# A change to a kernel

A Trainium2 kernel in raw Bass. Each change is traced through the code before it is run; then its result is given, and at the end why.

## The inputs

From the reference program:

~~~python
D_MODEL = 1024
BATCH = 1
SEQ = 512
DEPTH = 4
N_MIXERS = 3
HEAD_DIM = 64
N_HEADS = D_MODEL // HEAD_DIM
Q_BLOCK = 128
NSA_KV_GROUPS = 4
NSA_CMP_LEN = 32
NSA_CMP_STRIDE = 16
NSA_CMP_HIDDEN = 256
NSA_SEL_LEN = 64
NSA_TOP_N = 16
NSA_WINDOW = 512
NSA_IN_DIM = N_HEADS * HEAD_DIM + 6 * NSA_KV_GROUPS * HEAD_DIM + 3 * N_HEADS
SB_IN_DIM = 3 * N_HEADS * HEAD_DIM
SWA_KV_HEADS = 2
SWA_WINDOW = 128
SWA_IN_DIM = (N_HEADS + 2 * SWA_KV_HEADS) * HEAD_DIM
D_FF = 2816
CONV_WIDTH = 3
RMS_EPS = 1e-6
NEG_INF = -1e30
SEL_FORCE = 1e4
N_NSA_LAYERS = (DEPTH + 2) // 3
N_SB_LAYERS = (DEPTH + 1) // 3
N_SWA_LAYERS = DEPTH // 3
kernel_name = "hybrid_nsa_stickbreak_swasink_convffn"
_drawn_inputs = setup_inputs
def setup_inputs(seed: int = 0) -> dict:
    key = jax.random.key(seed)
    ks = jax.random.split(key, 20)
    f32 = jnp.float32
    hd = N_HEADS * HEAD_DIM
    def nrm(k, shape, fan_in):
        return jax.random.normal(k, shape, f32) * fan_in ** -0.5
    return {
        'x': jax.random.normal(ks[0], (BATCH, SEQ, D_MODEL), f32),
        'norm_g': 1.0 + 0.1 * jax.random.normal(ks[1], (DEPTH, 4, D_MODEL), f32),
        'nsa_w_in': nrm(ks[2], (N_NSA_LAYERS, D_MODEL, NSA_IN_DIM), D_MODEL),
        'nsa_cmp_pos': 0.1 * jax.random.normal(ks[3], (N_NSA_LAYERS, 2, NSA_CMP_LEN, HEAD_DIM), f32),
        'nsa_cmp_w1': nrm(ks[4], (N_NSA_LAYERS, 2, NSA_CMP_LEN * HEAD_DIM, NSA_CMP_HIDDEN), NSA_CMP_LEN * HEAD_DIM),
        'nsa_cmp_w2': nrm(ks[5], (N_NSA_LAYERS, 2, NSA_CMP_HIDDEN, HEAD_DIM), NSA_CMP_HIDDEN),
        'nsa_w_out': nrm(ks[6], (N_NSA_LAYERS, hd, D_MODEL), hd),
        'sb_w_in': nrm(ks[7], (N_SB_LAYERS, D_MODEL, SB_IN_DIM), D_MODEL),
        'sb_w_out': nrm(ks[8], (N_SB_LAYERS, hd, D_MODEL), hd),
        'swa_w_in': nrm(ks[9], (N_SWA_LAYERS, D_MODEL, SWA_IN_DIM), D_MODEL),
        'swa_sinks': 0.5 * jax.random.normal(ks[10], (N_SWA_LAYERS, N_HEADS), f32),
        'swa_w_out': nrm(ks[11], (N_SWA_LAYERS, hd, D_MODEL), hd),
        'ffn_w_up': nrm(ks[12], (DEPTH, D_MODEL, 2 * D_FF), D_MODEL),
        'ffn_conv_w': nrm(ks[13], (DEPTH, CONV_WIDTH, 2 * D_FF), CONV_WIDTH),
        'ffn_conv_b': 0.02 * jax.random.normal(ks[14], (DEPTH, 2 * D_FF), f32),
        'ffn_w_down': nrm(ks[15], (DEPTH, D_FF, D_MODEL), D_FF),
    }
def setup_inputs(seed=0):
    import zlib
    import numpy as np
    out = dict(_drawn_inputs(seed))
    spreads = {}
    factors = {}
    for name, (base, spread) in spreads.items():
        noise = np.random.default_rng([zlib.crc32(name.encode()), seed]).standard_normal(out[name].shape)
        drawn = base * np.exp(spread * noise) if base else spread * noise
        out[name] = jnp.asarray(drawn.astype(out[name].dtype))
    for name, factor in factors.items():
        out[name] = (out[name] * factor).astype(out[name].dtype)
    return out
~~~

## The kernel

This version passes the check below. Parts that the changes do not touch are left out, as marked.

~~~python
from contextlib import ExitStack
import numpy as np
import concourse.bass as bass
from concourse import mybir
F32 = mybir.dt.float32
F32R = mybir.dt.float32r
ALU = mybir.AluOpType
ACT = mybir.ActivationFunctionType
AX_X = mybir.AxisListType.X
P = 128
D = 1024
T = 512
DC = D // P
TC = T // P
DEPTH = 4
H = 16
DH = 64
G = 4
R = H // G
# ... lines 20 to 24 left out
NB = 32
EPS = 1e-6
SCALE = DH ** -0.5
LN_EXP = "natural_log_exp_and_others"
# ... lines 29 to 42 left out
class Marks:
    def __init__(self, sem, start=0):
        self.sem, self.n, self.off, self.first = sem, start, None, start
    def then(self, ins):
        ins.then_inc(self.sem, 1)
        self.n += 1
        return self.n if self.off is None else self.off + self.n
    def enter(self, i, per):
        self.off, self.first, self.per = i * per, self.n, per
# ... lines 52 to 63 left out
        for kind in kinds:
# ... lines 65 to 79 left out
def hybrid_layers(nc, ins, out, kinds=KIND):
    plan = Plan(kinds)
    base0 = (nc.sbuf_base + 63) // 64 * 64
    with ExitStack() as ctx:
        def sem(name):
            return ctx.enter_context(nc.semaphore(name))
        K = 1024
        A_ = 96 * K
        T_ = 184 * K
# ... lines 89 to 114 left out
        ident = Space(t_start + 16 * K + 256, small.end)("ident", [P, P], F32)
# ... lines 116 to 127 left out
        psum = ctx.enter_context(nc.psum_tensor("psum", [P, 8, 512], F32))
# ... lines 129 to 139 left out
        v_chain = sem("v_chain")
        s_chain = sem("s_chain")
# ... lines 142 to 166 left out
        for kind in kinds:
# ... lines 168 to 177 left out
        def load_unit(sp, src, u, i=None):
# ... lines 179 to 181 left out
        def load_units(sp, w, first, u0, count, done=0):
# ... lines 183 to 415 left out
        def act_ffn_panel(act, l, p, i, steps):
# ... lines 417 to 419 left out
            if 0 in steps:
                if i is None or p == 0:
                    act.wait_ge(conv_landed, 32 * (l + 1))
                for q in (0, 1, 2, 3):
# ... lines 424 to 426 left out
                    nc.scalar.activation(cv[:, o, :], xo[:, o, 2:T + 2], ACT.Identity, bias=conv_b[:, bass.ds(cc, 1)],
                                         scale=conv_w[:, 2, bass.ds(cc, 1)]).then_inc(tap_done, 1)
# ... lines 429 to 432 left out
            if 2 in steps:
                for a in range(2):
                    act.wait_ge(prod_done, n2 + (a + 1))
                    nc.scalar.activation(ah[:, bass.ds(col + a, 1), :], cv[:, 2 + a, :], ACT.Copy).then_inc(ah_done, 1)
        def dve_ffn_panel(dve, ch, l, p, i, steps):
# ... lines 438 to 441 left out
            if 0 in steps:
# ... lines 443 to 445 left out
                for q in range(4):
# ... lines 447 to 449 left out
                    nc.vector.tensor_tensor(xo[:, o, 2:T + 2], bank(pp, o), rb[:], ALU.mult).then_inc(xo_done, 1)
                dve.wait_ge(xo_done, n4 + 4)
                dve.sem_inc(evac_v, 1)
            for a in range(2):
                if 1 + a in steps:
# ... lines 455 to 460 left out
                    for o, m in zip((a, 2 + a), marks):
                        cc = col + (a + FC * (o // 2))
                        dve.wait_ge(v_chain, m)
                        nc.vector.scalar_tensor_tensor(
                            cv[:, o, :], xo[:, o, 0:T], conv_w[:, 0, bass.ds(cc, 1)], cv[:, o, :], ALU.mult, ALU.add).then_inc(conv_done, 1)
            if 3 in steps:
                for a in range(2):
                    dve.wait_ge(ah_done, n2 + (a + 1))
                    nc.vector.tensor_tensor(al[:, bass.ds(col + a, 1), :], cv[:, 2 + a, :],
                                            ah[:, bass.ds(col + a, 1), :].bitcast(F32), ALU.subtract).then_inc(a_ready, 1)
        def pool_ffn(pool, l):
            with pool.Fori(0, UP_PANELS) as i:
                for a in range(2):
                    pool.wait_ge(silu_done, i * 2 + (2 * UP_PANELS * l + a + 1))
                    pool.wait_ge(conv_done, i * 4 + (4 * UP_PANELS * l + 2 * a + 2))
                    nc.gpsimd.tensor_tensor(cv[:, 2 + a, :], cv[:, a, :], cv[:, 2 + a, :], ALU.mult).then_inc(prod_done, 1)
# ... lines 477 to 496 left out
        def split_hi8(act, u, i):
            act.wait_ge(raw_landed[u % RING], i * 32 + 16 * (u // RING + 1))
            act.wait_ge(units_done, i * 8 + (u - RING + 1))
            nc.scalar.activation(w_hi[:, u % RING, :], w_raw[:, u % RING, :], ACT.Copy).then_inc(hi_done, 1)
# ... lines 501 to 527 left out
        def tail(off, name, shape, dt=F32):
            return Space(t_start + 16 * K + 256 + 512 + off, small.end)(name, shape, dt)
# ... lines 530 to 557 left out
        w2v = ns("w2v", [P, 2, DH], F32)
# ... lines 559 to 578 left out
        hidv = hs("hidv", [P, 2, G, R, NB], F32)
        qs = Space(u2_at + 4 * K, u2_at + 8 * K)("qs", [P, 2, T], F32R)
        om = Space(u2_at, u2_at + 4 * K)("om", [P, 2, TC, DH], F32)
        sbs = Space(A_, T_)
        sq_t = sbs("sq_t", [P, DC, T], F32)
# ... lines 584 to 611 stand in the diff
        v_passed = sem("v_passed")
        g_passed = sem("g_passed")
        q_done = sem("q_done")
        glog_done = sem("glog_done")
        gate_turned = sem("gate_turned")
# ... lines 617 to 655 left out
        om_done = sem("om_done")
        oa_done = sem("oa_done")
        ott_done = sem("ott_done")
        oh_done = sem("oh_done")
        o_ready = sem("o_ready")
# ... lines 661 to 672 stand in the diff
            j = sum(x == kind for x in kinds[:l])
            first, w = MIX_UNITS[kind], ins[kind + "_in"]
            load_units(sp, w, first * j, u0, 4, 0 if l else AHEAD)
            if l:
                sp.wait_ge(units_done, plan.mix_u[l])
            if kind == "nsa":
                for dst, src in ((gw, "nsa_gw"), (w2k, "nsa_w2k"), (w2v, "nsa_w2v"), (pos, "nsa_pos")):
                    sp.dma_start(dst[:], ins[src][j]).then_inc(mix_landed, 16)
                for dst, src in ((dcm, "dcm"), (seen, "seen"), (dist, "dist"), (slopes, "slopes"), (sinks, "sinks")):
                    sp.dma_start(dst[:], ins[src]).then_inc(mix_landed, 16)
            elif kind == "swa":
# ... lines 684 to 691 stand in the diff
            nc.tensor.matmul(out, lh, rh, start=start, stop=False, **kw)
            nc.tensor.matmul(out, ll, rh, start=False, stop=False, **kw)
            return nc.tensor.matmul(out, lh, rl, start=False, stop=stop, **kw)
        def kv_panel(pe, p, us, js=range(4)):
            if 0 in js:
                panel_free(pe, p)
            for j in js:
# ... lines 699 to 702 left out
                for k in range(2):
# ... lines 704 to 707 left out
                    for t in range(TC):
                        tok = slice(t * P, (t + 1) * P)
                        mm = three(bank(p, 2 + t // 2)[:, 256 * (t % 2):256 * (t % 2) + 256], xh[:, c, tok], xl[:, c, tok],
                                   wh[:, k, 256:512], wl[:, k, 256:512], c == 0 and t % 2 == 0, c == DC - 1,
                                   skip_group_check=True)
                mm.then_inc(units_done, 1)
        def act_k(act, l, b, c0, n_o, rep=1):
            for o in range(n_o):
                act.wait_ge(kt_done, kc_before[l] + c0 + o + 1)
                for a in range(2):
                    g = 2 * o + a
                    src = ktmp[64 * a:64 * a + 64, b, o, :].unsqueeze(1).to_broadcast([64, rep, T])
                    for e in (a, 1 - a):
                        nc.scalar.activation(kh[b][64 * e:64 * e + 64, g * rep:(g + 1) * rep, :], src, ACT.Copy).then_inc(kh_done, 1)
        def dve_k_low(dve, ch, l, b, c0, n_o, rep=1):
            for o in range(n_o):
                dve.wait_ge(kh_done, 4 * (kc_before[l] + c0 + o + 1))
                m = None
                for a in range(2):
                    g = 2 * o + a
                    s_ = slice(64 * a, 64 * a + 64)
# ... lines 729 to 731 left out
                dve.wait_ge(v_chain, m)
                for a in range(2):
                    g = 2 * o + a
                    s_, d_ = slice(64 * a, 64 * a + 64), slice(64 * (1 - a), 64 * (1 - a) + 64)
# ... lines 736 to 738 left out
        def dve_q(dve, ch, l, half, p, u_end, scale, dst):
# ... lines 740 to 743 left out
            dve.wait_ge(v_chain, m)
            dve.sem_inc(evac_v, 1)
            dve.sem_inc(q_done, 1)
        def dve_k(dve, ch, l, b, p, u_end, n_o):
            dve.wait_ge(units_done, u_end)
            for o in range(n_o):
                nc.vector.tensor_tensor(ktmp[:, b, o, :], bank(p, o), rb[:], ALU.mult).then_inc(kt_done, 1)
        def act_v(act, ch, b, p, u_end):
# ... lines 752 to 755 left out
            act.wait_ge(s_chain, m)
            act.sem_inc(evac_s, 1)
            act.sem_inc(v_ready, 1)
# ... lines 759 to 771 left out
        def pe_attention(pe, l, kind):
# ... lines 773 to 775 left out
            def scores(it, s):
                w, s_ = s // n, s % n
                b, r, i, k0, nk = tl[s_]
                if i == TC - 1 and b == 0:
                    pe.wait_ge(qs_ready, it * R + (h0 + R * w + r + 1))
                if s >= 4:
                    pe.wait_ge(sm_done, it * n + (s0 + s - 3))
                lhs = qs[:, r % 2, i * P:(i + 1) * P]
                cols = slice(k0 * P, (k0 + nk) * P)
                out_ = psum[:, s % 4, 0:nk * P]
                kg = bass.ds(it + w, 1) if w or not isinstance(it, int) else slice(it, it + 1)
                nc.tensor.matmul(out_, lhs, kh[b][:, kg, cols].rearrange("p o t -> p (o t)"), start=True, stop=False)
                nc.tensor.matmul(out_, lhs, kl[b][:, kg, cols].rearrange("p o t -> p (o t)"), start=False, stop=True).then_inc(s_done, 1)
            def turn(it, more):
                def transposes(s):
                    b, r, i, k0, nk = tl[s]
                    pe.wait_ge(exp_done, it * n + (s0 + s + 1))
                    if s >= 2:
                        pe.wait_ge(ptv_done if s % 2 == 0 else pts_done, it * (n // 2) + (s0 // 2 + s // 2))
                    for j in range(nk):
                        mm = nc.tensor.transpose(psum[:, 4 + s % 2, j * P:(j + 1) * P], sp_[:, s % 4, j * P:(j + 1) * P], ident[:])
                    mm.then_inc(t_done, 1)
                def values(s):
                    b, r, i, k0, nk = tl[s]
                    pe.wait_ge(ptv_done if s % 2 == 0 else pts_done, it * (n // 2) + (s0 // 2 + s // 2 + 1))
                    job = s // 4
                    if i == TC - 1:
                        pe.wait_ge(om_done, it * (n // 4) + (OM_FREE + jobs_before[l] + job - 1))
                    for j in range(nk):
                        mm = nc.tensor.matmul(psum[:, 6 + job % 2, i * DH:(i + 1) * DH], pt[:, s % 2, j * P:(j + 1) * P],
                                              vt[b][:, k0 + j, bass.ds(it * DH, DH)], start=(j == 0), stop=(j == nk - 1),
                                              skip_group_check=True)
                    mm.then_inc(pv_done, 1)
# ... lines 809 to 820 left out
        def dve_attention(dve, ch, l, kind):
# ... lines 822 to 824 left out
            def queries(it, r):
                a = r % 2
                s_, d_ = slice(64 * a, 64 * a + 64), slice(64 * (1 - a), 64 * (1 - a) + 64)
                dve.wait_ge(qh_done, it * R + (h0 + r + 1))
                nc.vector.tensor_tensor(qs[d_, r % 2, :], qt[s_, bass.ds(it * 2 + r // 2, 1), :],
                                        qs[s_, r % 2, :].bitcast(F32), ALU.subtract).then_inc(qs_ready, 1)
            def biased(it, s):
# ... lines 832 to 839 left out
                bias = tb[:, r % 2, T - nk * P:T] if kind == "nsa" else tb[:, r % 2, 2 * P - nk * P:2 * P]
                c = 4 * job + i
                dve.sem_inc(v_passed, 1)
                x = nc.vector.tensor_tensor_reduce(out=sp_[:, s % 4, 0:nk * P], in0=psum[:, s % 4, 0:nk * P], in1=bias,
                                                   scale=1.0, scalar=3e38, op0=ALU.add, op1=ALU.min,
# ... lines 845 to 848 left out
            def lowest(it, s):
# ... lines 850 to 852 left out
                nc.vector.tensor_tensor(mins[:, c:c + 1], mins[:, c:c + 1],
                                        neg_sinks[:, bass.ds(it * R + (R * w + tl[s % n][1]), 1)], ALU.min).then_inc(mn_done, 1)
            def turn(it, more):
                def output(job, steps):
                    b, r = tl[4 * job][:2]
                    cs, rs = coef[:, job % 2, :], rsums[:, 4 * job:4 * job + 4]
                    if 0 in steps:
                        dve.wait_ge(exp_done, it * n + (s0 + 4 * job + 4))
                        if kind == "swa":
                            dve.wait_ge(es_done, it * (n // 4) + (job + 1))
                            mark[0] = ch.then(nc.vector.tensor_tensor(rs, rs, esink[:, job % 2, :], ALU.add))
                        else:
                            mark[0] = ch.then(nc.vector.tensor_scalar(rs, rs, 1e-30, None, ALU.max))
                    if 1 in steps:
                        dve.wait_ge(v_chain, mark[0])
                        mark[0] = ch.then(nc.vector.reciprocal(cs, rs))
                    if 2 in steps and kind == "nsa":
                        dve.wait_ge(v_chain, mark[0])
                        gate = gat[:, :, bass.ds(it * (R * 3) + (3 * r + 1 + b), 1)].rearrange("p t o -> p (t o)")
                        mark[0] = ch.then(nc.vector.tensor_tensor(cs, cs, gate, ALU.mult))
                    if 3 in steps:
                        dve.wait_ge(v_chain, mark[0])
                        dve.wait_ge(pv_done, it * n + (1 + s0 + 4 * job + 4))
                        bk = psum[:, 6 + job % 2, 0:TC * DH].rearrange("p (t d) -> p t d", d=DH)
                        bc = cs.unsqueeze(2).to_broadcast([P, TC, DH])
                        if kind == "nsa":
                            dve.wait_ge(oa_done, it * (n // 4) + (OM_FREE + oa0 + job - 1))
                            nc.vector.tensor_tensor(om[:, job % 2, :, :], bk, bc, ALU.mult).then_inc(om_done, 1)
                        else:
                            nc.vector.tensor_tensor(ot[:, :, bass.ds((it * R + r) * DH, DH)], bk, bc, ALU.mult).then_inc(om_done, 1)
# ... lines 883 to 915 left out
        def act_attention(act, l, kind):
# ... lines 917 to 920 left out
            def queries(it, r):
                a = r % 2
                s_ = slice(64 * a, 64 * a + 64)
# ... lines 924 to 926 left out
            def turn(it, more):
                def exps(s):
# ... lines 929 to 935 left out
                    nc.scalar.activation(sp_[:, s % 4, 0:nk * P], sp_[:, s % 4, 0:nk * P], ACT.Exp, scale=-1.0,
                                         bias=mins[:, c:c + 1], accum_out=rsums[:, c:c + 1]).then_inc(exp_done, 1)
                    if kind == "swa" and i == 0:
                        act.wait_ge(om_done, it * (n // 4) + (OM_FREE + j0 + job - 1))
                        nc.scalar.activation(esink[:, job % 2, :], mins[:, 4 * job:4 * job + 4], ACT.Exp, scale=1.0,
                                             bias=esink_bias(it, r)).then_inc(es_done, 1)
                def copy(s):
                    nk = tl[s][4]
                    act.wait_ge(t_done, it * n + (s0 + s + 1))
                    act.wait_ge(pv_done, it * n + (s0 + s))
                    nc.scalar.activation(pt[:, 1, 0:nk * P], psum[:, 5, 0:nk * P], ACT.Copy).then_inc(pts_done, 1)
# ... lines 947 to 961 left out
        def pool_attention(pool, l, kind):
# ... lines 963 to 972 left out
            def turn(it, more):
                def add(job):
                    b, r = tl[4 * job][:2]
                    dst = ot[:, :, bass.ds((it * R + r) * DH, DH)]
# ... lines 977 to 1121 left out
        qn_before = [sum({"nsa": 2, "sb": 4, "swa": 2}.get(x, 0) for x in kinds[:l]) for l in range(len(kinds))]
# ... lines 1123 to 1167 left out
        def dve_nsa(dve, ch, l):
# ... lines 1169 to 1179 left out
            for c in range(2):
                for o in range(2):
                    for a in range(2):
                        s_ = slice(64 * a, 64 * a + 64)
# ... lines 1184 to 1189 left out
            dve.wait_ge(mix_landed, 16 * small_before[l])
            for c in range(2):
                for g in range(G):
                    for half in range(2):
                        src = strided(u2, c, g, 8 * half)
                        pb = pos[:, c, 8 * half:8 * half + 8].unsqueeze(2).to_broadcast([P, 8, N_CMP])
                        m = ch.then(nc.vector.tensor_tensor(xcf[c][:, 8 * half:8 * half + 8, g, :], src, pb, ALU.add))
                dve.wait_ge(v_chain, m)
                dve.sem_inc(xcf_done, 1)
# ... lines 1199 to 1204 left out
            dve.sem_inc(evac_v, 1)
            dve.wait_ge(gate_sum, k + 1)
            nc.vector.tensor_tensor(glog[:], bank(p0 + 4, 3)[0:48, :], rb[0:48, :], ALU.mult).then_inc(glog_done, 1)
# ... lines 1208 to 1218 left out
            dve.wait_ge(v_chain, m)
            dve.sem_inc(hidv_done, 1)
# ... lines 1221 to 1223 left out
            for a in range(2):
                s_ = slice(64 * a, 64 * a + 64)
                nc.vector.tensor_copy(ck[s_, :, a, 0:N_CMP], bank(p0 + 4, 0)[s_, 0:NX].rearrange("p (g n) -> p g n", g=G))
            for r in range(R):
                s_ = slice(NB * r, NB * r + NB)
                z = nc.vector.tensor_copy(cvb[s_, :, r * DH:(r + 1) * DH], bank(p0 + 4, 1)[s_, 0:G * DH].rearrange("p (g d) -> p g d", g=G))
            m = ch.then(z)
            dve.wait_ge(v_chain, m)
            dve.sem_inc(evac_v, 1)
            dve.sem_inc(ckv_ready, 1)
# ... lines 1234 to 1242 left out
            for half in range(2):
# ... lines 1244 to 1247 left out
                dve.wait_ge(v_chain, m)
                dve.wait_ge(v_chain, ch.then(nc.vector.tensor_reduce(stat(0, half), v, AX_X, ALU.min)))
# ... lines 1250 to 1252 left out
            dve.sem_inc(evac_v, 1)
            for half in range(2):
                v = rows(half)
                dve.wait_ge(ce_done, 2 * k + half + 1)
                dve.wait_ge(v_chain, ch.then(nc.vector.tensor_reduce(stat(0, half), v, AX_X, ALU.add)))
                dve.wait_ge(v_chain, ch.then(nc.vector.tensor_scalar(stat(0, half), stat(0, half), 1e-30, None, ALU.max)))
                dve.wait_ge(v_chain, ch.then(nc.vector.reciprocal(stat(1, half), stat(0, half))))
                dve.wait_ge(v_chain, ch.then(nc.vector.tensor_tensor(stat(3, half), stat(1, half), stat(2, half), ALU.mult)))
                nc.vector.tensor_tensor(v, v, spread(3, half), ALU.mult).then_inc(cp_ready, 1)
# ... lines 1262 to 1273 left out
        def pool_nsa(pool, l):
            k = nsa_before[l]
            pool.wait_ge(mix_landed, 16 * small_before[l])
# ... lines 1277 to 1311 left out
        def act_swa(act, ch, l):
# ... lines 1313 to 1317 left out
            for t in range(TC):
                for g in range(SG):
                    src = bank(p0, 2)[:, t * P + g * DH:t * P + (g + 1) * DH]
                    m = ch.then(nc.scalar.activation(vt[0][:, t, g * P:(g + 1) * P].rearrange("p (e d) -> p e d", d=DH),
                                                     src.unsqueeze(1).to_broadcast([P, 2, DH]), ACT.Copy, scale=rt[:, t:t + 1]))
            act.wait_ge(s_chain, m)
            act.sem_inc(evac_s, 1)
            act.sem_inc(v_ready, 1)
            split_his(act, u0 + 3, 7)
            act.wait_ge(k_ready, kc_before[l] + 1)
            act.wait_ge(q_done, qn_before[l] + 2)
            act.wait_ge(mix_landed, 16 * small_before[l])
            act_attention(act, l, "swa")
            act_turn_o(act, l, plan.out_p[l])
            act_out(act, l)
        def dve_swa(dve, ch, l):
# ... lines 1334 to 1339 left out
            dve.sem_inc(evac_v, 1)
# ... lines 1341 to 1345 left out
            dve.wait_ge(mix_landed, 16 * small_before[l])
            dve.wait_ge(v_chain, ch.then(nc.vector.tensor_scalar(neg_sinks[:], sinks[:], -1.0, None, ALU.mult)))
            dve_attention(dve, ch, l, "swa")
            dve_turn_o(dve, l, plan.out_p[l])
            dve_out(dve, l)
        def pool_swa(pool, l):
# ... lines 1352 to 1361 stand in the diff
            pe_rsum(pe, n, p0 + 1, True)
            after_rsum(pe, p0 + 1, u0 + 4, n, True)
            for k in range(2, 4):
                x_panel(pe, p0 + k, u0 + 4 * k, n)
            for k in range(4, 6):
# ... lines 1367 to 1373 left out
                        for t in range(TC):
                            tok = slice(t * P, (t + 1) * P)
                            mm = three(bank(p0 + k, t), xh[:, c, tok], xl[:, c, tok], w_hi[:, u % RING, w_], w_lo[:, u % RING, w_],
                                       c == 0, c == DC - 1)
                    mm.then_inc(units_done, 1)
# ... lines 1379 to 1435 stand in the diff
            split_his(act, u0 + 1, 3)
            act_rb(act, ch, n, p0 + 1, True)
            split_his(act, u0 + 4, 17)
            for half in range(2):
                act.wait_ge(units_done, u0 + 20 + 4 * half)
                for t in range(TC):
                    m = ch.then(nc.scalar.activation(sv_t[:, t, 512 * half:512 * half + 512], bank(p0 + 4 + half, t), ACT.Copy,
                                                     scale=rt[:, t:t + 1]))
                act.wait_ge(s_chain, m)
                act.sem_inc(evac_s, 1)
# ... lines 1446 to 1471 stand in the diff
            n, u0, p0 = 2 * l, plan.mix_u[l], plan.mix_p[l]
            split_los(dve, u0 + 1, 3)
            dve.wait_ge(rb_done, n + 1)
            for k in range(4):
                split_lo(dve, u0 + 4 * k + 4 + AHEAD)
                dve_q(dve, ch, l, k % 2, p0 + k, u0 + 4 * k + 4, SCALE if k < 2 else 1.0, sq_t if k < 2 else sk_t)
                for j in range(5, 8):
# ... lines 1479 to 1528 stand in the diff
            {"nsa": act_nsa, "swa": act_swa, "sb": act_sb}[kind](act, ch, l)
# ... lines 1530 to 1536 stand in the diff
        @block.sync
        def _(sp):
            sp.dma_start(norm_g[:], ins["norm_g"]).then_inc(consts_landed, 16)
            sp.dma_start(ident[:], ins["ident"]).then_inc(consts_landed, 16)
            for k in range(DC // 2):
                sp.dma_start(h[:, 2 * k:2 * k + 2, :], ins["x"][:, 2 * k:2 * k + 2, :]).then_inc(x_landed[k], 16)
                if k < AHEAD:
                    load_unit(sp, ins[kinds[0] + "_in" if kinds[0] else "w_up"][k], k)
            for l, kind in enumerate(kinds):
                if l:
                    sp.wait_ge(conv_done, 4 * UP_PANELS * l)
                sp.dma_start(conv_w[:], ins["conv_w"][:, 3 * l:3 * l + 3, :]).then_inc(conv_landed, 16)
                sp.dma_start(conv_b[:], ins["conv_b"][:, l, :]).then_inc(conv_landed, 16)
                if kind:
                    sp_mixer(sp, l, kind)
                load_units(sp, ins["w_up"], UP_UNITS * l, plan.up_u[l], UP_UNITS, 0 if l or kind else AHEAD)
                load_units(sp, ins["w_down"], DOWN_UNITS * l, plan.down_u[l], DOWN_UNITS)
            last = per * len(kinds) - 1
            for c in range(DC):
                sp.wait_ge(h_done, 8 * last + c + 1)
                sp.dma_start(out[:, c, :], h[:, c, :]).then_inc(out_landed, 16)
            sp.wait_ge(out_landed, 16 * DC)
        @block.tensor
        def _(pe):
            pe.sem_inc(pv_done, 1)
            pe.wait_ge(ones_set, 1)
            for l, kind in enumerate(kinds):
# ... lines 1564 to 1567 left out
        def _(act):
            ch = Marks(s_chain)
            nc.scalar.preload_act_table_set(LN_EXP)
# ... lines 1571 to 1573 left out
            for l, kind in enumerate(kinds):
# ... lines 1575 to 1585 left out
        def _(dve):
            ch = Marks(v_chain)
            dve.sem_inc(om_done, OM_FREE)
# ... lines 1589 to 1600 left out
        def _(pool):
            ch = Marks(g_chain)
            pool.sem_inc(oa_done, OM_FREE)
# ... lines 1604 to 1618 left out
def layout(x, norm_g, nsa_w_in, nsa_cmp_pos, nsa_cmp_w1, nsa_cmp_w2, nsa_w_out, sb_w_in, sb_w_out,
# ... lines 1620 to 1628 left out
    a["nsa_in"] = np.zeros((len(w1) * 28, P, 1024), np.float32)
    for j, w in enumerate(nsa_w_in):
# ... lines 1631 to 1635 left out
    w2 = nsa_cmp_w2.reshape(-1, 2, 2, P, DH).transpose(1, 0, 3, 2, 4)
    a["nsa_w2k"] = np.concatenate([w2[0], w2[0]], axis=-1)
    a["nsa_w2v"] = w2[1]
    a["nsa_pos"] = nsa_cmp_pos.reshape(-1, 2, CMP_LEN // 2, P).transpose(0, 3, 1, 2)
    a["nsa_out"] = np.concatenate([units(w) for w in nsa_w_out])
    a["sb_in"] = np.concatenate([units(w) for w in sb_w_in])
    a["sb_out"] = np.concatenate([units(w) for w in sb_w_out])
    swa_kv = swa_w_in[:, :, 1024:].reshape(-1, 2, 4, P, 256).transpose(0, 1, 3, 2, 4).reshape(-1, 2, P, 1024)
    a["swa_in"] = np.concatenate([x for kv, w in zip(swa_kv, swa_w_in) for x in (kv, units(w[:, :1024]))])
    a["swa_out"] = np.concatenate([units(w) for w in swa_w_out])
    a["sinks"] = np.broadcast_to(swa_sinks[0], (P, H))
    a["w_down"] = np.concatenate([units(w) for w in ffn_w_down])
    return a
def constants():
    huge = 1e33
    p, j = np.arange(P)[:, None], np.arange(T)[None, :]
    a = {"ident": np.eye(P)}
    d = T - P + p - j
    a["dist"] = np.where(d >= 0, d, huge)
    j = j[:, :2 * P]
    d = P + p - j
    a["dist_w"] = np.where((d >= 0) & (d < P), d, huge)
    a["dist_w"] = np.concatenate([a["dist_w"], a["dist_w"]], axis=1)
    a["slopes"] = np.broadcast_to(2.0 ** (-8.0 * np.arange(1, H + 1) / H), (P, H))
    end = np.arange(N_CMP) * CMP_STRIDE + CMP_LEN - 1
    d = (np.arange(T).reshape(TC, P).T)[:, :, None] - end
# ... lines 1662 to 1670 stand in the diff
    from concourse.bass_utils import run_bass_kernel_spmd
    nc = bacc.Bacc("TRN2", target_bir_lowering=False, num_devices=1)
    arrays = layout(**{k: np.asarray(v) for k, v in inputs.items()})
    arrays.update(constants())
    arrays = {k: np.ascontiguousarray(v) for k, v in arrays.items()}
    ins = {k: nc.dram_tensor(k, v.shape, mybir.dt.from_np(v.dtype), kind="ExternalInput").ap() for k, v in arrays.items()}
    out = nc.dram_tensor("out", (P, DC, T), F32, kind="ExternalOutput").ap()
    hybrid_layers(nc, ins, out)
    r = run_bass_kernel_spmd(nc, [arrays], core_ids=[0])
    got = r.results[0]["out"]
    return np.ascontiguousarray(got.transpose(2, 1, 0).reshape(1, T, D))
~~~

## The check

Each version is built for the chip and then run in the instruction-level simulator with its race detector on. The run must end, and the outputs must be finite and agree with the reference within bounds. A version can fail by a data race, a semaphore race, a deadlock, NaN or inf, wrong values, a read of memory that it has not written, or a refusal by the build. The simulator fills memory that was never written with NaN and refuses most reads of bytes that still belong to an earlier tile.

## Change 1, to the kernel above

~~~diff
--- before.py
+++ after.py
@@ -584,28 +584,19 @@
         sk_t = sbs("sk_t", [P, DC, T], F32)
         sv_t = sbs("sv_t", [P, TC, D], F32)
         so_t = sbs("so_t", [P, TC, D], F32)
-        NT = 1280
-        sb_sp = sbs("sb_sp", [P, 2, NT], F32)
-        sb_w = sbs("sb_w", [P, 2, NT], F32)
-        sb_k = sbs("sb_k", [P, 2, T], F32)
         sb_t = Space(t_start, t_start + 16 * K + 256)
-        sb_l = sb_t("sb_l", [P, 2, NT], F32)
-        sb_q = sb_t("sb_q", [P, 2, T], F32)
-        later = sb_t("later", [P, 3, P], F32)
-        neg_tri = tail(0, "neg_tri", [P, P])
-        neg_mask = tail(512, "neg_mask", [P, P])
-        neg_ones = tail(1024, "neg_ones", [P, P])
-        ident_b = tail(1536, "ident_b", [P, P], mybir.dt.bfloat16)
-        mask_b = tail(1792, "mask_b", [P, P], mybir.dt.bfloat16)
-        zc_done = sem("zc_done")
+        keep = sb_t("keep", [P, 3, T], F32)
+        share = sb_t("share", [P, 3, T], F32)
+        wt = sb_t("wt", [P, 2, T], F32)
+        left = [sbs(f"left{x}", [P, T + 2], F32) for x in range(5)]
+        own = tail(0, "own", [P, T])
         z_done = sem("z_done")
-        l_done = sem("l_done")
-        later_done = sem("later_done")
-        sb_consts = sem("sb_consts")
-        sb_consts_part = sem("sb_consts_part")
-        spm_done = sem("spm_done")
-        c_done = sem("c_done")
+        keep_done = sem("keep_done")
+        share_done = sem("share_done")
+        left_set = sem("left_set")
         a_done = sem("a_done")
+        wt_turned = sem("wt_turned")
+        wt_done = sem("wt_done")
         spv_done = sem("spv_done")
         so_done = sem("so_done")
         mix_landed = sem("mix_landed")
@@ -661,12 +652,13 @@
         JOBS = {"nsa": 2 * H, "swa": H, "sb": 0, None: 0}
         jobs_before = [sum(JOBS[x] for x in kinds[:l]) for l in range(len(kinds) + 1)]
         sb_before = [sum(x == "sb" for x in kinds[:l]) for l in range(len(kinds))]
+        SB_TILES = 5 * H // 2
         nsa_before = [sum(x == "nsa" for x in kinds[:l]) for l in range(len(kinds))]
         heads_before = [H * sum(x in ("nsa", "swa") for x in kinds[:l]) for l in range(len(kinds))]
         kvs_before = [sum({"nsa": 2, "swa": 1}.get(x, 0) for x in kinds[:l]) for l in range(len(kinds))]
         kc_before = [sum({"nsa": 4, "swa": 1}.get(x, 0) for x in kinds[:l]) for l in range(len(kinds))]
         oa_before = [sum({"nsa": 2 * H}.get(x, 0) for x in kinds[:l]) for l in range(len(kinds))]
-        smalls = {"nsa": 9, "sb": 2, "swa": 3}
+        smalls = {"nsa": 9, "sb": 1, "swa": 3}
         small_before = [sum(smalls.get(x, 0) for x in kinds[:l + 1]) for l in range(len(kinds))]
         def sp_mixer(sp, l, kind):
             u0 = plan.mix_u[l]
@@ -684,8 +676,7 @@
                 for dst, src in ((dist, "dist_w"), (slopes, "slopes"), (sinks, "sinks")):
                     sp.dma_start(dst[:], ins[src]).then_inc(mix_landed, 16)
             else:
-                for dst, src in ((neg_tri, "neg_tri"), (neg_mask, "neg_mask")):
-                    sp.dma_start(dst[:], ins[src]).then_inc(mix_landed, 16)
+                sp.dma_start(own[:], ins["own"]).then_inc(mix_landed, 16)
             load_units(sp, w, first * j + 4, u0 + 4, first - 4)
             load_units(sp, ins[kind + "_out"], OUT_UNITS * j, plan.out_u[l], OUT_UNITS)
         def three(out, lh, ll, rh, rl, start, stop, **kw):
@@ -1352,10 +1343,10 @@
             pool.wait_ge(mix_landed, 16 * small_before[l])
             pool.wait_ge(q_done, qn_before[l] + 1)
             pool_attention(pool, l, "swa")
-        OFF = {0: 0, 1: 512, 3: 896, 2: 1024}
-        HT = H
-        def sb_banks(e):
-            return psum[:].rearrange("p b n -> p (b n)")[:, 1536 * (e % 2):1536 * (e % 2) + NT]
+        def sb_tile(s):
+            e = 2 * (s // 5)
+            return [[(e, 3, 0)], [(e, 2, 0), (e, 0, 3 * P)], [(e + 1, 3, 0)], [(e + 1, 2, 0), (e + 1, 0, 3 * P)],
+                    [(e, 1, 0), (e + 1, 1, 2 * P)]][s % 5]
         def pe_sb(pe, l):
             n, u0, p0 = 2 * l, plan.mix_u[l], plan.mix_p[l]
             first_panel(pe, p0, u0, n)
@@ -1379,57 +1370,42 @@
             panel_free(pe, p0 + 7)
             pe.wait_ge(v_ready, kvs_before[l] + 2)
             pe.wait_ge(mix_landed, 16 * small_before[l])
-            pe.wait_ge(sb_consts, sb_before[l] + 1)
-            for it in range(H // HT):
-                def scores(e):
-                    if e % 2 == 0:
-                        pe.wait_ge(zc_done, it * (HT // 2) + (e // 2 + 1))
-                    if e >= 2:
-                        pe.wait_ge(a_done, it * HT + (e - 1))
+            pe.wait_ge(q_done, qn_before[l] + 4)
+            n0 = SB_TILES * sb_before[l]
+            def scores(s):
+                if s >= 4:
+                    pe.wait_ge(share_done, n0 + s - 3)
+                for e, i, at_ in sb_tile(s):
                     s_ = slice(64 * (e % 2), 64 * (e % 2) + 64)
-                    Z = sb_banks(e)
-                    for j in range(TC):
-                        nc.tensor.matmul(Z[:, OFF[j]:OFF[j] + T - j * P], sb_k[s_, e // 2 % 2, j * P:(j + 1) * P],
-                                         sb_q[s_, e // 2 % 2, j * P:T], start=(j < TC - 1), stop=False, skip_group_check=True)
-                        mm = nc.tensor.matmul(Z[:, OFF[j]:OFF[j] + P], ident_b[:], mask_b[:], start=False, stop=True,
-                                              skip_group_check=True)
-                    mm.then_inc(z_done, 1)
-                def sums(e):
-                    pe.wait_ge(spm_done, it * HT + (e + 1))
-                    Z = sb_banks(e)
-                    for j in range(TC):
-                        nc.tensor.matmul(Z[:, OFF[j]:OFF[j] + T - j * P], neg_tri[:], sb_sp[:, e % 2, OFF[j]:OFF[j] + T - j * P],
-                                         start=False, stop=False, skip_group_check=True)
-                    for j in range(TC - 1):
-                        nc.tensor.matmul(Z[:, OFF[j] + P:OFF[j] + 2 * P], neg_ones[:], sb_sp[:, e % 2, OFF[j + 1]:OFF[j + 1] + P],
-                                         start=False, stop=(j == TC - 2), skip_group_check=True)
-                    pe.wait_ge(later_done, it * HT + (e + 1))
-                    nc.tensor.matmul(Z[:, OFF[1] + 2 * P:OFF[1] + 3 * P], neg_ones[:], later[:, 0, :], start=False, stop=True,
-                                     skip_group_check=True)
-                    mm = nc.tensor.matmul(Z[:, OFF[0] + 2 * P:OFF[0] + 4 * P], neg_ones[:], later[:, 1:3, :].rearrange("p a q -> p (a q)"),
-                                          start=False, stop=True, skip_group_check=True)
-                    mm.then_inc(c_done, 1)
-                def values(e):
-                    pe.wait_ge(a_done, it * HT + (e + 1))
-                    if e >= 2:
-                        pe.wait_ge(so_done, it * HT + (e - 1))
-                    for i in range(TC):
-                        for j in range(i + 1):
-                            o = OFF[j] + (i - j) * P
-                            mm = nc.tensor.matmul(psum[:, 6 + e % 2, i * DH:(i + 1) * DH], sb_w[:, e % 2, o:o + P],
-                                                  sv_t[:, j, bass.ds((it * HT + e) * DH, DH)], start=(j == 0), stop=(j == i),
-                                                  skip_group_check=True)
-                    mm.then_inc(spv_done, 1)
-                scores(0)
-                scores(1)
-                for e in range(HT):
-                    sums(e)
-                    if e:
-                        values(e - 1)
-                    if e + 2 < HT:
-                        scores(e + 2)
-                values(HT - 1)
-                pe.wait_ge(so_done, it * HT + HT)
+                    mm = nc.tensor.matmul(psum[:, s % 4, at_:at_ + (i + 1) * P], sq_t[s_, e // 2, i * P:(i + 1) * P],
+                                          sk_t[s_, e // 2, 0:(i + 1) * P], start=True, stop=True, skip_group_check=True)
+                mm.then_inc(z_done, 1)
+            def transposes(s):
+                pe.wait_ge(a_done, n0 + s + 1)
+                if s >= 2:
+                    pe.wait_ge(wt_done, n0 + s - 1)
+                for j in range(TC):
+                    mm = nc.tensor.transpose(psum[:, 4 + s % 2, j * P:(j + 1) * P], share[:, s % 3, j * P:(j + 1) * P], ident[:])
+                mm.then_inc(wt_turned, 1)
+            def values(s):
+                pe.wait_ge(wt_done, n0 + s + 1)
+                if s % 5 == 0 and s:
+                    pe.wait_ge(so_done, SB_TILES // 5 * sb_before[l] + s // 5)
+                for e, i, at_ in sb_tile(s):
+                    for j in range(i + 1):
+                        mm = nc.tensor.matmul(psum[:, 6 + e % 2, i * DH:(i + 1) * DH], wt[:, s % 2, at_ + j * P:at_ + (j + 1) * P],
+                                              sv_t[:, j, e * DH:(e + 1) * DH], start=(j == 0), stop=(j == i), skip_group_check=True)
+                mm.then_inc(spv_done, 1)
+            for s in range(4):
+                scores(s)
+            for s in range(SB_TILES):
+                transposes(s)
+                if s + 4 < SB_TILES:
+                    scores(s + 4)
+                if s:
+                    values(s - 1)
+            values(SB_TILES - 1)
+            pe.wait_ge(so_done, SB_TILES // 5 * (sb_before[l] + 1))
             pe_out(pe, l, so_t)
         def act_sb(act, ch, l):
             n, u0, p0 = 2 * l, plan.mix_u[l], plan.mix_p[l]
@@ -1446,26 +1422,34 @@
                 act.sem_inc(v_ready, 1)
                 if half == 0:
                     split_his(act, u0 + 21, 3)
-            for it in range(H // HT):
-                def logs(e):
-                    act.wait_ge(z_done, it * HT + (e + 1))
-                    if e >= 2:
-                        act.wait_ge(spm_done, it * HT + (e - 1))
-                    b = sb_l[:, e % 2, :]
-                    act.wait_ge(s_chain, ch.then(nc.scalar.activation(b, sb_banks(e), ACT.Abs)))
-                    act.wait_ge(s_chain, ch.then(nc.scalar.activation(b, b, ACT.Exp, scale=-1.0)))
-                    nc.scalar.activation(b, b, ACT.Ln, bias=1.0).then_inc(l_done, 1)
-                def share(e):
-                    act.wait_ge(c_done, it * HT + (e + 1))
-                    if e >= 2:
-                        act.wait_ge(spv_done, it * HT + (e - 1))
-                    nc.scalar.activation(sb_w[:, e % 2, :], sb_banks(e), ACT.Exp).then_inc(a_done, 1)
-                logs(0)
-                for e in range(HT):
-                    if e + 1 < HT:
-                        logs(e + 1)
-                    share(e)
-                act.wait_ge(so_done, it * HT + HT)
+            nc.scalar.preload_act_table(ACT.Sigmoid)
+            n0 = SB_TILES * sb_before[l]
+            def sigmoids(s):
+                act.wait_ge(z_done, n0 + s + 1)
+                if s >= 3:
+                    act.wait_ge(a_done, n0 + s - 2)
+                nc.scalar.activation(keep[:, s % 3, :], psum[:, s % 4, :], ACT.Sigmoid, scale=-1.0).then_inc(keep_done, 1)
+                if s >= 3:
+                    act.wait_ge(wt_turned, n0 + s - 2)
+                nc.scalar.activation(share[:, s % 3, :], psum[:, s % 4, :], ACT.Sigmoid).then_inc(share_done, 1)
+            def copy(s):
+                act.wait_ge(wt_turned, n0 + s + 1)
+                if s >= 2:
+                    act.wait_ge(spv_done, n0 + s - 1)
+                nc.scalar.activation(wt[:, s % 2, :], psum[:, 4 + s % 2, :], ACT.Copy).then_inc(wt_done, 1)
+            def output(c):
+                act.wait_ge(spv_done, n0 + 5 * c + 5)
+                nc.scalar.activation(so_t[:, :, 2 * c * DH:2 * (c + 1) * DH].rearrange("p t (e d) -> p e t d", d=DH),
+                                     psum[:, 6:8, 0:TC * DH].rearrange("p e (t d) -> p e t d", d=DH), ACT.Copy).then_inc(so_done, 1)
+            for s in range(SB_TILES):
+                sigmoids(s)
+                if s:
+                    copy(s - 1)
+                if s >= 6 and s % 5 == 1:
+                    output(s // 5 - 1)
+            copy(SB_TILES - 1)
+            output(SB_TILES // 5 - 1)
+            nc.scalar.preload_act_table_set(LN_EXP)
             act_turn_o(act, l, plan.out_p[l])
             act_out(act, l)
         def dve_sb(dve, ch, l):
@@ -1479,50 +1463,31 @@
                     split_lo(dve, u0 + 4 * k + j + AHEAD)
             split_los(dve, u0 + 20, 4)
             dve.wait_ge(mix_landed, 16 * small_before[l])
-            nc.vector.tensor_copy(ident_b[:], ident[:]).then_inc(sb_consts_part, 1)
-            nc.vector.tensor_copy(mask_b[:], neg_mask[:]).then_inc(sb_consts_part, 1)
-            nc.vector.memset(neg_ones[:], -1.0).then_inc(sb_consts_part, 1)
-            dve.wait_ge(sb_consts_part, 3 * (sb_before[l] + 1))
-            dve.sem_inc(sb_consts, 1)
-            for it in range(H // HT):
-                def sticks(e):
-                    dve.wait_ge(l_done, it * HT + (e + 1))
-                    if e >= 2:
-                        dve.wait_ge(c_done, it * HT + (e - 1))
-                    nc.vector.scalar_tensor_tensor(sb_sp[:, e % 2, :], sb_banks(e), 0.0, sb_l[:, e % 2, :], ALU.max, ALU.add).then_inc(spm_done, 1)
-                    dve.wait_ge(spm_done, it * HT + (e + 1))
-                    if e:
-                        dve.wait_ge(c_done, it * HT + e)
-                    def part(j, q):
-                        return sb_sp[:, e % 2, OFF[j] + (q - j) * P:OFF[j] + (q - j + 1) * P]
-                    ch.then(nc.vector.tensor_tensor(later[:, 0, :], part(2, 3), part(3, 3), ALU.add))
-                    m2 = ch.then(nc.vector.tensor_tensor(later[:, 1, :], part(1, 2), part(2, 2), ALU.add))
-                    dve.wait_ge(v_chain, m2)
-                    nc.vector.tensor_tensor(later[:, 2, :], part(1, 3), later[:, 0, :], ALU.add).then_inc(later_done, 1)
-                def output(e):
-                    dve.wait_ge(spv_done, it * HT + (e + 1))
-                    nc.vector.tensor_copy(so_t[:, :, bass.ds((it * HT + e) * DH, DH)],
-                                          psum[:, 6 + e % 2, 0:TC * DH].rearrange("p (t d) -> p t d", d=DH)).then_inc(so_done, 1)
-                for e in range(HT):
-                    sticks(e)
-                    if e >= 2:
-                        output(e - 2)
-                output(HT - 2)
-                output(HT - 1)
+            n0 = SB_TILES * sb_before[l]
+            for x in range(5):
+                nc.vector.memset(left[x][:], 0.0).then_inc(left_set, 1)
+            dve.wait_ge(left_set, 5 * (sb_before[l] + 1))
+            def sticks(s):
+                buf, parts = left[s % 5], sb_tile(s)
+                dve.wait_ge(keep_done, n0 + s + 1)
+                for q, (e, i, at_) in enumerate(parts):
+                    n = (i + 1) * P
+                    lo = at_ + q
+                    m = ch.then(nc.vector.tensor_tensor_scan(
+                        backward(buf, lo, n), backward(keep[:, s % 3, :], at_, n), own[:, 0:n], 0.0, ALU.mult, ALU.add))
+                dve.wait_ge(share_done, n0 + s + 1)
+                dve.wait_ge(v_chain, m)
+                for q, (e, i, at_) in enumerate(parts):
+                    n = (i + 1) * P
+                    x = nc.vector.tensor_tensor(share[:, s % 3, at_:at_ + n], share[:, s % 3, at_:at_ + n],
+                                                buf[:, at_ + q + 1:at_ + q + 1 + n], ALU.mult)
+                x.then_inc(a_done, 1)
+            for s in range(SB_TILES):
+                sticks(s)
             dve_turn_o(dve, l, plan.out_p[l])
             dve_out(dve, l)
-        def pool_sb(pool, l):
-            pool.wait_ge(mix_landed, 16 * small_before[l])
-            pool.wait_ge(q_done, qn_before[l] + 4)
-            for it in range(H // HT):
-                def pair(c):
-                    if c >= 2:
-                        pool.wait_ge(z_done, it * HT + (2 * c - 2))
-                    nc.gpsimd.tensor_copy(sb_k[:, c % 2, :], sk_t[:, bass.ds(it * (HT // 2) + c, 1), :].rearrange("p o t -> p (o t)"))
-                    nc.gpsimd.tensor_copy(sb_q[:, c % 2, :], sq_t[:, bass.ds(it * (HT // 2) + c, 1), :].rearrange("p o t -> p (o t)")).then_inc(zc_done, 1)
-                for c in range(HT // 2):
-                    pair(c)
-                pool.wait_ge(z_done, it * HT + HT)
+        def backward(t, lo, n):
+            return t[:, lo:lo + n][:, ::-1]
         def pe_mixer(pe, l, kind):
             {"nsa": pe_nsa, "swa": pe_swa, "sb": pe_sb}[kind](pe, l)
         def act_mixer(act, ch, l, kind):
@@ -1530,7 +1495,8 @@
         def dve_mixer(dve, ch, l, kind):
             {"nsa": dve_nsa, "swa": dve_swa, "sb": dve_sb}[kind](dve, ch, l)
         def pool_mixer(pool, ch, l, kind):
-            {"nsa": pool_nsa, "swa": pool_swa, "sb": pool_sb}[kind](pool, l)
+            if kind != "sb":
+                {"nsa": pool_nsa, "swa": pool_swa}[kind](pool, l)
         block = ctx.enter_context(nc.Block())
         with_mix = kinds[0] is not None
         per = 2 if with_mix else 1
@@ -1662,9 +1628,7 @@
     a["dcm"] = np.full((P, TC, NB), huge)
     a["dcm"][:, :, :N_CMP] = np.where(d >= 0, d, huge)
     a["seen"] = (d >= 0).any(axis=2)
-    q = np.arange(P)
-    a["neg_tri"] = -1.0 * (q[:, None] >= q[None, :])
-    a["neg_mask"] = np.where(q[:, None] < q[None, :], 0.0, -1e30)
+    a["own"] = np.arange(P)[:, None] == P - 1 - np.arange(T)[None, :]
     return {k: np.ascontiguousarray(v, dtype=np.float32) for k, v in a.items()}
 def kernel(**inputs):
     import concourse.bacc as bacc
~~~

### Trace

1. Hunks in order.
- Buffers: `sb_sp`, `sb_w`, `sb_k`, `sb_l`, `sb_q`, `later` and five tail constants go. `keep`, `share` [P,3,T] and `wt` [P,2,T] enter `sb_t`, five `left` [P,514] enter `sbs`, and `own` [P,T] sits at `tail(0)`. New semaphores: `keep_done`, `share_done`, `left_set`, `wt_turned`, `wt_done`.
- `SB_TILES` = 40; `smalls["sb"]` drops from 2 to 1.
- `sp_mixer`: one DMA of `own`.
- `sb_tile(s)` replaces `OFF` and `sb_banks`.
- `pe_sb`: scores in banks 0-3, transposes in 4-5, values in 6-7; adds a wait on `q_done`.
- `act_sb`: Sigmoid table, `sigmoids`, `copy`, `output`.
- `dve_sb`: memsets, reversed scans, product into `share`; `pool_sb` goes; `backward` is added.
- `pool_mixer` skips "sb"; the constant `own`.

2. Space. `sb_t` holds 16640 bytes and needs 6144 + 6144 + 4096 = 16384, so 256 are spare. `sbs` holds 90112 and needs 4 × 16384 + 5 × 2080 = 75936. `own` needs 2048 bytes from tail offset 0; the removed constants ended at 1792 + 256 = 2048, the same extent.

3. Small DMA count. One DMA increments by 16 and `smalls` says 1, so `16 * small_before[l]` is the full total. The DVE waits for it before reading `own`.

4. Tile map. For s=0..4, e=0: s=0 is head 0, i=3, columns 0:512. s=1 is head 0, i=2 at 0:384 and i=0 at 384:512. s=2 and s=3 repeat this for head 1. s=4 is i=1 of head 0 at 0:256 and of head 1 at 256:512. Every bank is written in full before the sigmoids read 512 columns. At s=39, e=14, with e+1=15 and chunk 7, all in range.

5. Two `start=True` scores in one bank: is the first part lost? The Trainium skill, PSUM — Partial Sum Buffer, says the first flag clears written-bits and leaves data. Each score group is one matmul, so nothing accumulates afterwards. For s%5=4, part one uses partitions 0:64 and part two 64:128, both K=64, back to back into bank s%4 over all 128 output partitions. These are different row tiles. The same page states that different row tiles cannot write one bank at once and that software must synchronise them. No wait stands between `sq_t[s_, ...]` with e even and e+1 in the loop; the only increment is after the last part. The old `scores(e)` kept each head in its own banks (offset 1536·(e%2), banks 0-2 against 3-5), so this pairing is new. It first occurs at s=4, bank 0, columns 0:256 and 256:512. Disjoint columns do not help, since the collision unit is bank × quadrant. This is an unordered same-bank pair.

6. Neighbouring scores across s. s=1 (rows 0:64, bank 1) and s=2 (rows 64:128, bank 2) use different banks. `scores(s+4)` follows a full-array transpose into bank 4 or 5, again a different bank. Only the case in step 5 remains.

7. Score bank reuse. `scores(4)` waits `share_done >= 1`, the second ACT read of bank 0. The `keep` read precedes it on the strict FIFO ACT queue. The DVE increments `a_done` 1 only after waiting on `keep_done` 1, and `transposes(0)` waits on it before `scores(4)`, so the keep read is complete.

8. `keep` and `share` rings, three slots. `sigmoids(3)` waits `a_done >= 1`, which follows `v_chain >= m` on tile 0's last scan. For `share` it also waits `wt_turned >= 1`, the transposes of tile 0. At s=39 both values are 37, that is tile 36, slot 0. The rings are closed.

9. `left`. For two-part tiles, q=0 writes 0:384 and the product reads 1:385; column 384 is never scanned because q=1 writes 385:513 and reads 386:514. Columns 384 and 513 keep the memset zero. At s%5=4, the writes are 0:256 and 257:513, and the reads end at 257 and 514. One-part tiles write 0:512 and read 1:513. The pattern is fixed per s%5, so the zeros stay. Is the rewrite at s+5 ordered after the product at s? `keep_done` s+6 follows ACT's wait `a_done >= s+3`, which covers it. The memsets follow `dve_q`'s wait on `units_done` and end at `left_set >= 5`; the earlier users of those `sbs` bytes are in left-out lines.

10. Values of the scan. Reversed index k is key n-1-k. `own[p,k]` is 1 at k=127-p, key n-128+p, the query's own position. The state is 0 for later keys, 1 at the own key, and then a product of `keep`. Reading at key+1 gives the product over keys strictly between, and 0 for keys at or after the query. Times sigmoid(z), this is the stick-breaking weight, matching the old exp(z − Σ softplus over keys j to t−1). Whether the builder takes a step of −1 for the scan is something the Trainium skill does not say; all inputs start at partition 0.

11. Banks 4-5 and `wt`. `transposes(2)` waits `wt_done >= 1`, the copy out of bank 4. `copy(2)` waits `spv_done >= 1`, the read of `wt` slot 0. `values(s)` waits `wt_done >= s+1`. All three line up.

12. Banks 6-7. Each (e,i) group finishes before the next starts in its bank, so the cleared bits harm nothing, and these matmuls use all 128 rows. `values(5)` waits `so_done >= 1`; `output(0)` waits `spv_done >= 5`. Over five tiles, i=0..3 of both banks are written. The last output waits on 40, and PE ends on `so_done >= 8`.

13. Deadlock? The PE order is T0, S4, T1, S5, V0, and so on; T5, S9, V4, T6, S10, V5. The ACT order is sig5, copy4, sig6, copy5, out0. sig6 needs `z_done` 7 (S6, after T2), `a_done` 4 and `wt_turned` 4. copy5 needs T5 and V3. out0 needs V4, which needs copy4. T6 needs sig6 and copy4, S10 needs `share_done` 7, and V5 needs out0. Each need points backward, so there is no cycle.

14. Removed waits. The pool's `q_done` wait moves to PE at the same value, covering `sq_t` and `sk_t`. `sb_consts` guarded only removed constants. ACT's closing `so_done` wait is gone, and ACT now writes `so_t` itself. `act_turn_o` and `pe_out` are left out, while PE still waits for all eight outputs. The table set is restored by `preload_act_table_set(LN_EXP)`.

15. Weighing. The counts, space and arithmetic hold. The one printed fault is step 5: two row-tile matmuls into one PSUM bank with no semaphore between them, first at s=4 in layer 1. It depends on the detector treating same-queue row tiles as unordered, so it is likely rather than certain. The reversed scan operand is an unknown met earlier at build, but no printed line condemns it. The forecast is a PSUM bank conflict reported as a data race.

Verdict before the run: it fails with a data race (chance of passing: 38 in 100).

### Result

The version failed with a data race.

~~~text
PsumBankConflict: PSUM bank conflict (core 0): PE WRITE(psum) and the earlier PE WRITE(psum) both use PSUM bank 0, partitions 0-31, and nothing orders them: the earlier instruction is PE instruction #4090 and engine PE is only synchronized with PE instructions through #4080. PSUM collision: two Tensor Engine matmuls from different row tiles (stationary operands at SBUF partitions 0 and 64, tiling mode 64x128) write the same PSUM bank quadrant (partitions 0-127 and 0-127) without ordering. The PE array runs different row tiles of one tiling mode concurrently; on trn2 this is NRT error 1004 (PSUM_COLLISION) at 4 or more fp32 columns per matmul and silently wrong sums at 1-2 columns.
Prior Instruction I-5373 :  PE Matmult wait:S[share_done]>=1 out=[dt.float32@psum_set:[[4096, 128], [1, 256]]] in=[dt.float32@sk_t_119_set:[[4096, 64], [1, 256]], dt.float32@sq_t_118_set+128:[[4096, 64], [1, 128]]] start_tensor_calc=True stop_tensor_calc=True tile_size=(64, 128) tile_position=(0, 0) 
Current Instruction I-5374 :  PE Matmult out=[dt.float32@psum_set+256:[[4096, 128], [1, 256]]] in=[dt.float32@sk_t_119_set+262144:[[4096, 64], [1, 256]], dt.float32@sq_t_118_set+262272:[[4096, 64], [1, 128]]] start_tensor_calc=True stop_tensor_calc=True tile_size=(64, 128) tile_position=(64, 0)  update:S[z_done]++1
~~~

## Trying a fix

Step 5 found it. PE instruction #4090, I-5373, and I-5374 are the two parts of `sb_tile(4)`: columns 0:256 and 256:512 of bank 0, from partitions 0 and 64. A repair must put the first part's completion before the second; a PE wait does so and leaves the tile map alone.

~~~diff
--- before.py
+++ after.py
@@ -598,4 +598,5 @@
         wt_turned = sem("wt_turned")
         wt_done = sem("wt_done")
+        part_done = sem("part_done")
         spv_done = sem("spv_done")
         so_done = sem("so_done")
@@ -1380,4 +1381,7 @@
                     mm = nc.tensor.matmul(psum[:, s % 4, at_:at_ + (i + 1) * P], sq_t[s_, e // 2, i * P:(i + 1) * P],
                                           sk_t[s_, e // 2, 0:(i + 1) * P], start=True, stop=True, skip_group_check=True)
+                    if s % 5 == 4 and e % 2 == 0:
+                        mm.then_inc(part_done, 1)
+                        pe.wait_ge(part_done, SB_TILES // 5 * sb_before[l] + s // 5 + 1)
                 mm.then_inc(z_done, 1)
             def transposes(s):
~~~

The even head's part raises `part_done`, and PE waits for it before the odd head's matmul, so the row tiles are ordered in all eight mixed tiles. Counts run 1 to 8 and nothing else waits on them. The new semaphore still leaves one fewer than before the change. Scans over two-part tiles, the `left` bytes and the `wt` slots may meet their first test here; their printed waits hold, so a pass is likely. Chance of passing: 84 in 100.

The patched version passed the check.

The run confirms that ordering the two parts ends the conflict, and that the forecast's later doubts about scans, `left` and `wt` raised nothing; the patched version was not run on a chip. This cures the fault: the odd head's matmul starts after the even head's has completed. It gives up the overlap of those two matmuls in the eight mixed tiles. Ordering is not the only repair, although the try says that a repair must do it: `sb_tile` could instead pair heads of one parity, with `values` and `output` changed to match.

## Why change 1 failed

The rule is in the Trainium skill, PSUM — Partial Sum Buffer: different row tiles may not write one bank at once, and software must order them. Each of these matmuls writes 256 columns, so a chip could raise the error (not run). The earlier kernel sliced by parity too, but `1536 * (e % 2)` kept even heads in banks 0-2 and odd heads in banks 3-5.

The trace in hindsight. Step 5 decided it, and its cause holds. The message settles step 15's doubt: same-queue matmuls from different row tiles of one tiling mode count as unordered.

The build accepted the step of −1 from step 10, and the patched version keeps those scans, which settles the simulator only; the chip was not run. No second fault showed once the two parts were ordered.

Some points rested on left-out lines: the tail extent in step 2 (`small.end`), `dve_q`'s wait on `units_done` and the earlier `sbs` users in step 9, `act_turn_o` and `pe_out` in step 14, and "layer 1" in step 15.

To carry over. When a change packs several matmuls with K below 128 into one PSUM bank, compare the start partitions of their operands. Writes from different row tiles of one tiling mode to one bank × quadrant must be ordered, for example by a semaphore, moved to separate banks or quadrants, or put on one row tile. Disjoint columns are not enough.
